# A change to a kernel

A Trainium2 kernel in raw Bass. Each change is traced through the code before it is run; then its result is given, and at the end why.

## The inputs

From the reference program:

~~~python
D_MODEL = 1024
BATCH = 1
SEQ = 512
DEPTH = 1
CHUNK = 64
D_MIX = D_MODEL
HEAD_DIM = 64
RWKV_DIM = D_MIX // 4
RWKV_HEADS = RWKV_DIM // HEAD_DIM
RWKV_W_LORA = 64
RWKV_A_LORA = 64
RWKV_G_LORA = 128
RWKV_GN_EPS = 64e-5
POOL_DIM = D_MIX // 4
POOL_WINDOWS = (2, 4, 8, 16)
POOL_GROUP = POOL_DIM // len(POOL_WINDOWS)
FOX_DIM = D_MIX - RWKV_DIM - POOL_DIM
FOX_HEADS = FOX_DIM // HEAD_DIM
QUERY_BLOCK = 128
N_EXPERTS = 32
TOP_K = 4
D_FF = D_MODEL
SWIGLU_LIMIT = 7.0
SWIGLU_ALPHA = 1.702
EXPERT_BLOCK = 128
NORM_EPS = 1e-6
RWKV_IN = 3 * RWKV_DIM + RWKV_W_LORA + RWKV_A_LORA + RWKV_G_LORA
FOX_IN = 3 * FOX_DIM + FOX_HEADS
P_IN = RWKV_IN + POOL_DIM + FOX_IN
kernel_name = "hybrid_rwkv7_pool_fox_moe_adaln"
_drawn_inputs = setup_inputs
def setup_inputs(seed: int = 0) -> dict:
    key = jax.random.key(seed)
    ks = iter(jax.random.split(key, 40))
    nrm = lambda shape, s: jax.random.normal(next(ks), shape, jnp.float32) * s
    L, D, E = DEPTH, D_MODEL, N_EXPERTS
    return {
        "x": nrm((BATCH, SEQ, D), 1.0),
        "c": nrm((BATCH, D), 1.0),
        "ada_w": nrm((L, D, 6 * D), 0.5 * D ** -0.5),
        "ada_b": nrm((L, 6 * D), 0.02),
        "norm1": 1.0 + nrm((L, D), 0.05),
        "w_in": nrm((L, D, P_IN), D ** -0.5),
        "w_out": nrm((L, D_MIX, D), D_MIX ** -0.5),
        "rwkv_mu": 0.5 + nrm((L, RWKV_IN), 0.1),
        "rwkv_w0": -2.5 + nrm((L, RWKV_DIM), 1.0),
        "rwkv_w_up": nrm((L, RWKV_W_LORA, RWKV_DIM), 0.5 * RWKV_W_LORA ** -0.5),
        "rwkv_a0": nrm((L, RWKV_DIM), 0.1),
        "rwkv_a_up": nrm((L, RWKV_A_LORA, RWKV_DIM), 0.5 * RWKV_A_LORA ** -0.5),
        "rwkv_g_up": nrm((L, RWKV_G_LORA, RWKV_DIM), RWKV_G_LORA ** -0.5),
        "rwkv_k_k": 0.85 + nrm((L, RWKV_DIM), 0.05),
        "rwkv_k_a": 1.0 + nrm((L, RWKV_DIM), 0.05),
        "rwkv_r_k": nrm((L, RWKV_HEADS, HEAD_DIM), 0.1),
        "rwkv_ln_w": 1.0 + nrm((L, RWKV_DIM), 0.05),
        "rwkv_ln_b": nrm((L, RWKV_DIM), 0.02),
        "pool_w": nrm((L, len(POOL_WINDOWS), POOL_GROUP, POOL_GROUP), POOL_GROUP ** -0.5),
        "pool_scale": 1.0 + nrm((L, POOL_DIM), 0.1),
        "fox_b_f": 2.0 + nrm((L, FOX_HEADS), 1.0),
        "norm2": 1.0 + nrm((L, D), 0.05),
        "router_w": nrm((L, D, E), D ** -0.5),
        "router_b": nrm((L, E), 0.01),
        "moe_w_gu": nrm((L, E, D, 2 * D_FF), D ** -0.5),
        "moe_b_gu": nrm((L, E, 2 * D_FF), 0.01),
        "moe_w_down": nrm((L, E, D_FF, D), D_FF ** -0.5),
        "moe_b_down": nrm((L, E, D), 0.01),
        "norm_f": 1.0 + nrm((D,), 0.05),
    }
def setup_inputs(seed=0):
    import zlib
    import numpy as np
    out = dict(_drawn_inputs(seed))
    spreads = {}
    factors = {'norm1': 3.493,
     'rwkv_w_up': 5.399,
     'rwkv_a0': 6.611,
     'rwkv_a_up': 2.755,
     'rwkv_k_k': 50.792,
     'rwkv_k_a': 5.164,
     'rwkv_ln_w': 38.089,
     'rwkv_ln_b': 64.0,
     'pool_scale': 2.946,
     'router_b': 46.776,
     'moe_b_gu': 64.0,
     'moe_b_down': 64.0,
     'norm2': 7.539}
    for name, (base, spread) in spreads.items():
        noise = np.random.default_rng([zlib.crc32(name.encode()), seed]).standard_normal(out[name].shape)
        drawn = base * np.exp(spread * noise) if base else spread * noise
        out[name] = __import__('jax').numpy.asarray(drawn.astype(out[name].dtype))
    for name, factor in factors.items():
        out[name] = (out[name] * factor).astype(out[name].dtype)
    return out
~~~

## The kernel

This version passes the check below. Parts that the changes do not touch are left out, as marked.

~~~python
from contextlib import ExitStack
import numpy as np
import concourse.bass as bass
from concourse import mybir
F32 = mybir.dt.float32
F32R = mybir.dt.float32r
BF16 = mybir.dt.bfloat16
I32 = mybir.dt.int32
U32 = mybir.dt.uint32
ALU = mybir.AluOpType
ACT = mybir.ActivationFunctionType
AX_X = mybir.AxisListType.X
P = 128
D = 1024
S = 512
KT = D // P
TT = S // P
HD = 64
# ... lines 19 to 22 left out
NC = S // CHUNK
POOL_WINDOWS = (2, 4, 8, 16)
PAD = max(POOL_WINDOWS)
FOX = 512
FH = FOX // HD
# ... lines 28 to 33 left out
E = 32
# ... lines 35 to 42 left out
SM = HD ** -0.5
ADA_BLOCKS = 6 * D // 512
ADA_FIRST = 2 * D // 512
LEVELS = 6
CHUNKS = 12
RAW_SLOTS = 8
# ... lines 49 to 55 stand in the diff
           "v": "A", "pz": "A", "f": "AD", "pm": "A", "trAV": "A", "trBK": "D",
           "MP": "AD", "NP": "D", "M": "D", "T": "A", "XA": "D", "XB": "D", "NV": "A", "W": "A",
           "QY": "AD", "GH": "A"}
JOB_BANKS = 3
def plan():
# ... lines 61 to 63 left out
    steps += [("q", n) for n in range(4)]
    steps += [("lora", n) for n in range(6)]
    steps += [("k", n) for n in range(4)]
# ... lines 67 to 74 stand in the diff
    for q in range(2):
        for j in range(2):
            t = 2 * q + j
            solve += [(kind, t, par) for kind in ("MP", "M", "NP") for par in range(2)]
        for lv in range(1, LEVELS):
            solve += [("T", 2 * q + j, lv) for j in range(2)]
            for j in range(2):
                if lv < LEVELS - 1:
                    solve.append(("XA", 2 * q + j, lv))
                solve.append(("XB", 2 * q + j, lv))
        for kind in ("NV", "W", "QY"):
            solve += [(kind, 2 * q + j) for j in range(2)]
        solve += [("GH", 2 * q + j, cc) for j in range(2) for cc in range(2)]
# ... lines 88 to 91 left out
    done = early
    placed = 0
    for n, s in enumerate(solve):
        steps.append(s)
# ... lines 96 to 105 stand in the diff
STEPS = plan()
JOBS = [s for s in STEPS if s[0] not in ("fox", "acc")]
JOB = {s: n for n, s in enumerate(JOBS)}
def reads_through(engine, job):
    return sum(engine in READERS[s[0]] for s in JOBS[:JOB[job] + 1])
def build(nc, a, out):
    with ExitStack() as ctx:
        def sb(name, shape, dt=F32):
# ... lines 114 to 120 stand in the diff
            if hi <= FV_LO:
# ... lines 122 to 128 stand in the diff
        causal = sb("causal", [P, P], BF16)
        lvl = sb("lvl", [P, LEVELS, P])
# ... lines 131 to 137 stand in the diff
        g_up = sb("g_up", [P, RW])
        pool_w = sb("pool_w", [P, CT, HD])
        cT = sb("cT", [P, KT])
        cs = sb("cs", [P, KT])
        rcnt = sb("rcnt", [P, CT, PAD])
        fix = sb("fix", [P, PAD])
# ... lines 144 to 150 stand in the diff
        bsel = sb("bsel", [P, E], BF16)
        sel = sb("sel", [P, 1], F32R)
        sat = sb("sat", [P, 1])
        iotaE = sb("iotaE", [P, E])
        iotaJ = sb("iotaJ", [P, MAXOV])
        zeroE = sb("zeroE", [P, E])
# ... lines 157 to 160 left out
        tok = sb("tok", [P, NB], U32)
        icol = [sb(f"icol{s}", [P, 1], U32) for s in range(2)]
        gates = sb("gates", [P, TT, TOPK])
# ... lines 164 to 169 stand in the diff
        R3 = lambda off, x, y: Rc(off, off + x * y).rearrange("p (x y) -> p x y", x=x)
        blk = [W3(4096 * s, KT, 512) for s in range(2)]
        def pair(off):
# ... lines 173 to 175 left out
        QT = W3(8192, CT, S)
        Yin = W3(9216, CT, S)
# ... lines 178 to 180 left out
        Bt = W3(18432, CT, S)
        Kt = W3(19456, CT, S)
        Kh = W3(20480, CT, S)
        Bh = W3(21504, CT, S)
        L = W3(22528, CT, S)
        WG = W3(23552, 2, S)
# ... lines 187 to 189 left out
        lnY, lnC, lnS = [W3(1024 * n, CT, S) for n in range(3)]
        mod = [Rc(D * n, D * n + D) for n in range(6)]
        gT = R3(0, CT, S)
        rkv = R3(1024, CT, S)
        condB = R3(6144, KT, P)
# ... lines 195 to 209 stand in the diff
        fmin = Rc(24736, 25248)
        zraw = Rc(23584, 24612).rearrange("p (b t) -> p b t", b=2)
        MU, W0, A0, KK_, KA, RK, LNW, LNB, PSC = 0, 8, 10, 12, 14, 16, 18, 20, 22
        rw_sb = R3(6144, KT, E)
        rb = Rc(6400, 6432)
        lgs = R3(6432, TT, E)
        top = R3(6560, TT, 8)
        idxu = R3(6592, TT, 8).bitcast(U32)
        idxf = R3(6624, TT, 8)
        maskb = Rc(6656, 6720).bitcast(BF16).rearrange("p (t e) -> p t e", t=TT)
        rank = Rc(6720, 6848)
        rge = Rc(6848, 6976)
        cnt = Rc(6976, 7008)
        ovf = Rc(7008, 7040)
        ovc = Rc(7040, 7072)
        slotf = Rc(7072, 7088)
        tf = Rc(7088, 7104)
        ovx = Rc(7104, 7120)
        gsum = Rc(7120, 7124)
        oh = Rc(24736, 25248).rearrange("p (t k e) -> p t k e", t=TT, k=TOPK)
        lane_oh = R3(17408, TT * TOPK, BLK)
        block_oh = R3(19456, TT * TOPK, NB)
        iotaL = Rc(14336, 14336 + BLK)
        iotaB = Rc(14336 + BLK, 14336 + BLK + NB)
        tokf = Rc(14592, 14592 + TT)
        braw = R3(17408, 2, 512)
        gm = R3(22528, TT, E)
        gmT = Rc(22656, 23168)[0:E, :]
        norm2B = Rc(14336, 15360)
        xi = Wt[:, 0:P].bitcast(I32)
        yi = Wt[:, P:2 * P].bitcast(I32)
        h2_d = nc.dram_tensor("h2_rows", (S, D), F32, kind="Internal").ap()
# ... lines 242 to 249 stand in the diff
        bias_in = sem("bias_in")
        bias2_in = sem("bias2_in")
# ... lines 252 to 279 left out
        kk_unit = sem("kk_unit")
        elem_pool = sem("elem_pool")
# ... lines 282 to 287 stand in the diff
        fox_mx = sem("fox_mx")
        fox_ex = sem("fox_ex")
        fox_nm = sem("fox_nm")
        fox_tr = sem("fox_tr")
        fox_pa = sem("fox_pa")
        fox_pd = sem("fox_pd")
        fox_pv = sem("fox_pv")
        fox_oe = sem("fox_oe")
# ... lines 296 to 386 left out
        def _(sp):
# ... lines 388 to 390 left out
            for n, (kind, c) in enumerate(BLOCKS):
# ... lines 392 to 400 left out
                else:
                    sp.dma_start(dst[:, :, 0:256], win_v[:, :, COL_POOL:COL_POOL + 256]).then_inc(blk_in[n % 2], 16)
                    sp.dma_start(dst[:, :, 256:256 + FH], win_v[:, :, COL_F:COL_F + FH]).then_inc(blk_in[n % 2], 16)
            sp.dma_start(Rc(2 * D, LATE), a["ada_b"][0, 2 * D:LATE].partition_broadcast(P)).then_inc(bias2_in, 16)
            sp.dma_start(Rc(LATE, 6 * D), a["ada_b"][0, LATE:6 * D].partition_broadcast(P)).then_inc(bias2_in, 16)
# ... lines 406 to 420 left out
            sp.wait_ge(fox_oe, 4)
# ... lines 422 to 435 left out
        def _(pool):
            n_chain = [0]
            def link(ins):
                n_chain[0] += 1
                ins.then_inc(pool_chain, 1)
                pool.wait_ge(pool_chain, n_chain[0])
            g = nc.gpsimd
            link(g.memset(ident[:], 0.0))
            link(g.affine_select(out=ident[:], in_=ident[:], compare_op=ALU.not_equal, fill=1.0, base=0,
                                 pattern=[[-1, P]], channel_multiplier=1))
            link(g.memset(strict[:], 0.0))
            link(g.affine_select(out=strict[:], in_=strict[:], compare_op=ALU.is_ge, fill=1.0, base=0,
                                 pattern=[[-1, P]], channel_multiplier=1))
            link(g.tensor_copy(strictb[:], strict[:]))
            link(g.memset(onesb[:], 1.0))
            link(g.memset(zeroE[:], 0.0))
            link(g.memset(epsc[:], NORM_EPS))
            link(g.memset(bsel[:], 0.0))
            for quad in range(4):
                link(g.affine_select(out=bsel[:], in_=bsel[:], compare_op=ALU.not_equal, fill=1.0, base=-E * quad,
                                     pattern=[[-1, E]], channel_multiplier=1))
            link(g.memset(sat[:], LIMIT))
            link(g.iota(iotaE[:], pattern=[[1, E]], base=0, channel_multiplier=0,
                        allow_small_or_imprecise_dtypes=True))
            link(g.iota(iotaJ[:], pattern=[[1, MAXOV]], base=0, channel_multiplier=0,
                        allow_small_or_imprecise_dtypes=True))
            link(g.iota(xi, pattern=[[0, P]], base=0, channel_multiplier=1))
            link(g.iota(yi, pattern=[[1, P]], base=0, channel_multiplier=0))
            link(g.memset(blockones[:], 0.0))
            for h in range(2):
                link(g.memset(blockones[HD * h:HD * h + HD, HD * h:HD * h + HD], 1.0))
            link(g.memset(causal[:], 0.0))
# ... lines 468 to 475 stand in the diff
            link(g.iota(rcnt[:], pattern=[[0, CT], [1, PAD]], base=1, channel_multiplier=0,
                        allow_small_or_imprecise_dtypes=True))
# ... lines 478 to 482 left out
            pool.dma_start(y_d[E * BLK:NB * BLK, :].rearrange("(b p) d -> p b d", p=P),
                           zero_src.unsqueeze(1).to_broadcast([P, MAXOV, D])).then_inc(y_zero, 16)
            for ct in range(CT):
# ... lines 486 to 489 left out
                n = S + PAD
# ... lines 491 to 508 left out
            for q in range(2):
                for j in range(2):
# ... lines 511 to 513 left out
                    g.tensor_tensor(X[j], X[j], bc(ident[:]), ALU.add).then_inc(solve_pool, 1)
                    g.tensor_tensor(XT[j], XT[j], bc(ident[:]), ALU.add).then_inc(solve_pool, 1)
# ... lines 516 to 525 left out
        def _(act):
            n_chain = [0]
            def link(ins):
                n_chain[0] += 1
                ins.then_inc(act_chain, 1)
                act.wait_ge(act_chain, n_chain[0])
            s = nc.scalar
            with nc.allow_non_contiguous_dma(reason="per-channel parameters, one column each"):
# ... lines 534 to 541 left out
                act.dma_start(cols[0:FH, 24:25], a["fox_b_f"].rearrange("o f -> f o")).then_inc(small_in, 16)
            act.dma_start(up[0:HD, :], a["rwkv_w_up"][0]).then_inc(small_in, 16)
            act.dma_start(up[HD:P, :], a["rwkv_a_up"][0]).then_inc(small_in, 16)
# ... lines 545 to 547 left out
            act.dma_start(Rc(0, 2 * D), a["ada_b"][0, 0:2 * D].partition_broadcast(P)).then_inc(bias_in, 16)
# ... lines 549 to 551 left out
            for t in range(TT):
                if t >= 2:
                    act.wait_ge(sq_done, t - 1)
                s.activation(htmp[:, t % 2, :], x_sb[:, t, :], ACT.Square,
                             accum_out=ss[:, t:t + 1]).then_inc(sq_done, 1)
            act.wait_ge(ms_rdy, 1)
            s.activation(rstd[:], rstd[:], ACT.Sqrt).then_inc(rms_rdy, 1)
# ... lines 559 to 584 stand in the diff
                if kind == "lora" and step[1] == 0:
                    act.wait_ge(shifted, 7)
                    s.activation(WG[0:HD, 0, :], WG[0:HD, 0, :], ACT.Tanh).then_inc(lora_in, 1)
# ... lines 588 to 595 left out
                if kind == "pz" and step[1] == 0:
                    for ct in range(CT):
                        act.wait_ge(logs, ct + 1)
                        job_done(act, ("rk", ct))
                        s.activation(AR[:, ct, 1, :], L[:, ct, :], ACT.Exp)
                        s.activation(AR[:, ct, 0, :], AR[:, ct, 0, :], ACT.Exp)
                        s.activation(Kt[:, ct, :], L[:, ct, :], ACT.Exp, scale=-1.0)
                        s.activation(Kh[:, ct, :], Kh[:, ct, :], ACT.Exp)
                        s.activation(gam[:, ct, :], L[:, ct, :].rearrange("p (c s) -> p c s", s=CHUNK)[:, :, CHUNK - 1],
                                     ACT.Exp).then_inc(exps, 1)
# ... lines 606 to 644 left out
                elif kind == "MP":
                    t, par = step[1], step[2]
# ... lines 647 to 657 left out
                elif kind == "QY":
                    t = step[1]
                    ins = s.activation(Yin[:, :, P * t:P * t + P],
                                       b.rearrange("p (c w t) -> p c w t", c=CT, w=2)[:, :, 1, :], ACT.Copy)
                elif kind == "GH":
                    t, cc = step[1], step[2]
                    act.wait_ge(y_zero, 16)
                    ins = s.activation(GH[:, :, 2 * t + cc, :], b[:, 0:RW].rearrange("p (x m) -> p x m", x=CT), ACT.Copy)
                ins.then_inc(act_read, 1)
                if kind == "f":
                    act.wait_ge(act_read, reads_through("A", step))
                    link(s.activation(fln[0:FH, :], fln[0:FH, :], ACT.Exp, scale=-1.0))
                    s.activation(fln[0:FH, :], fln[0:FH, :], ACT.Ln, bias=1.0).then_inc(f_ln, 1)
# ... lines 671 to 676 left out
            for ct in range(CT):
                act.wait_ge(y_scl, ct + 1)
                s.activation(lnC[:, ct, :], lnC[:, ct, :], ACT.Identity, scale=cols[:, LNW + ct:LNW + ct + 1],
                             bias=cols[:, LNB + ct:LNB + ct + 1]).then_inc(y_aff, 1)
        @block.vector
        def _(dve):
            n_chain = [0]
            def link(ins):
                n_chain[0] += 1
                ins.then_inc(dve_chain, 1)
# ... lines 687 to 692 stand in the diff
            ge = [Wt[:, (3 + n) * P:(4 + n) * P] for n in range(LEVELS + 1)]
            for n in range(LEVELS + 1):
                link(v.scalar_tensor_tensor(out=ge[n], in0=xf, scalar=float(1 << n), in1=strict[:],
                                            op0=ALU.is_ge, op1=ALU.mult))
            for n in range(LEVELS):
                link(v.tensor_tensor(lvl[:, n, :], ge[n], ge[n + 1], ALU.subtract))
            link(v.tensor_tensor(strict[:], strict[:], ge[LEVELS], ALU.subtract))
            link(v.tensor_tensor(incl[:], strict[:], ident[:], ALU.add))
            link(v.tensor_scalar(lvl0T[:], xf, 1.0, None, ALU.is_equal))
            link(v.tensor_tensor(lvl0T[:], lvl0T[:], lvl[:, 0, :], ALU.subtract))
            for ct in range(CT):
                for h in range(2):
                    w = float(POOL_WINDOWS[2 * ct + h])
                    link(v.tensor_scalar(rcnt[HD * h:HD * h + HD, ct, :], rcnt[HD * h:HD * h + HD, ct, :], w, None, ALU.min))
            link(v.reciprocal(rcnt[:], rcnt[:]))
# ... lines 708 to 710 left out
            v.tensor_copy(condB, cs[:].unsqueeze(2).to_broadcast([P, KT, P])).then_inc(cond_rdy, 1)
# ... lines 712 to 714 left out
            link(v.reciprocal(rstd[:], rstd[:]))
            z_dest = [rT[:, 0, :], rT[:, 1, :], kT[:, 0, :], kT[:, 1, :], vT[:, 0, :], vT[:, 1, :],
                      WG[:, 0, :], WG[:, 1, :]]
            bc2 = lambda m: m.unsqueeze(1).to_broadcast([P, 2, P])
# ... lines 719 to 747 stand in the diff
                    if (b, h) == (ADA_FIRST, 0):
                        link(v.memset(ones_row, 1.0))
# ... lines 750 to 804 left out
                if kind == "kkn":
# ... lines 806 to 813 left out
                    v.tensor_tensor(Kh[:, ct, :].rearrange("p (c s) -> p c s", s=CHUNK),
                                    Lc[:, :, CHUNK - 1:CHUNK].to_broadcast([P, NC, CHUNK]), Lc,
                                    ALU.subtract).then_inc(logs, 1)
# ... lines 817 to 837 left out
                elif kind == "MP":
                    t, par = step[1], step[2]
                    j = t % 2
                    bv = b.rearrange("p (h w t) -> p h w t", h=2, w=2)
                    v.tensor_tensor(par_heads(XT[j], par), bv[:, :, 0, :], bc2(lvl[:, 0, :]), ALU.mult)
                    ins = v.tensor_tensor(par_heads(PbT[j], par), bv[:, :, 1, :], bc2(incl[:]), ALU.mult)
# ... lines 844 to 846 left out
                elif kind == "NP":
                    t, par = step[1], step[2]
                    j = t % 2
                    bv = b.rearrange("p (h w t) -> p h w t", h=2, w=2)
                    v.tensor_tensor(par_heads(NT[j], par), bv[:, :, 0, :], bc2(strict[:]), ALU.mult)
                    ins = v.tensor_tensor(par_heads(PkT[j], par), bv[:, :, 1, :], bc2(incl[:]), ALU.mult)
# ... lines 853 to 858 left out
                elif kind == "QY":
                    t = step[1]
                    ts = slice(P * t, P * t + P)
                    ins = v.tensor_tensor(QT[:, :, ts], b.rearrange("p (c w t) -> p c w t", c=CT, w=2)[:, :, 0, :],
                                          AR[:, :, 1, ts], ALU.add)
                ins.then_inc(dve_read, 1)
                if kind == "f":
# ... lines 866 to 872 stand in the diff
                                               in1=AR[:, ct, 0, :], op0=ALU.mult, op1=ALU.mult).then_inc(elem_dve, 1)
                        v.tensor_tensor(AR[:, ct, 1, :], rT[:, ct, :], AR[:, ct, 1, :], ALU.mult)
# ... lines 875 to 877 left out
                if step in (("f", 0), ("trBK", TT - 1)):
                    ct = ("f", "trBK").index(kind)
                    dve.wait_ge(pool_sum, ct + 1)
                    for h in range(2):
                        hs = slice(HD * h, HD * h + HD)
                        tt = (tA, tB)[h][hs, :]
                        link(v.tensor_tensor(fix[hs, :], tt[:, PAD:2 * PAD], rcnt[hs, ct, :], ALU.mult))
                        link(v.tensor_tensor(fix[hs, :], fix[hs, :], pz[hs, ct, PAD:2 * PAD], ALU.subtract))
                        link(v.scalar_tensor_tensor(out=tt[:, PAD:PAD + S], in0=tt[:, PAD:PAD + S],
                                                    scalar=1.0 / POOL_WINDOWS[2 * ct + h], in1=pz[hs, ct, PAD:PAD + S],
                                                    op0=ALU.mult, op1=ALU.subtract))
                        last = v.tensor_copy(tt[:, PAD:2 * PAD], fix[hs, :])
# ... lines 890 to 894 left out
            for c in range(NC - 1):
                if c:
                    dve.wait_ge(st_new, c)
                for ct in range(CT):
                    ins = v.scalar_tensor_tensor(out=stmp[:, ct, :], in0=ST[:, ct, c, :], scalar=gam[:, ct, c:c + 1],
                                                 in1=GH[:, ct, c, HD:P], op0=ALU.mult, op1=ALU.add)
                link(ins)
                dve.wait_ge(st_mm, c + 1)
                v.tensor_tensor(ST[:, :, c + 1, :], ps[:, 5, 0:P].rearrange("p (x v) -> p x v", x=CT), stmp[:],
                                ALU.add).then_inc(st_new, 1)
            for ct in range(CT):
                dve.wait_ge(y_mm, 1)
                v.tensor_tensor(lnY[:, ct, :], ps[:, 3 + ct, :], Yin[:, ct, :], ALU.add).then_inc(y_sum, 1)
            for ct in range(CT):
                dve.wait_ge(mean_mm, ct + 1)
                v.scalar_tensor_tensor(out=lnC[:, ct, :], in0=ps[:, 6 + ct, :], scalar=-1.0 / HD, in1=lnY[:, ct, :],
                                       op0=ALU.mult, op1=ALU.add).then_inc(y_cen, 1)
            for ct in range(CT):
                dve.wait_ge(var_mm, ct + 1)
                v.tensor_scalar(lnY[:, ct, :], ps[:, 3 + ct, :], 1.0 / HD, GN_EPS, ALU.mult, ALU.add).then_inc(var_rdy, 1)
                dve.wait_ge(std_rdy, ct + 1)
                link(v.reciprocal(lnY[:, ct, :], lnY[:, ct, :]))
# ... lines 917 to 922 left out
        def _(pe):
            mm = nc.tensor.matmul
            def head(h):
                return HD * (h % 2), h // 2
            pe.wait_ge(cond_rdy, 1)
            pe.wait_ge(cst_dve, 1)
            for step in STEPS:
                kind = step[0]
# ... lines 931 to 970 stand in the diff
                    read_by(pe, JOBS[n - JOB_BANKS])
                b = job_bank(step)
                if kind == "ada" and step[1] >= ADA_FIRST:
                    pe.wait_ge(ada_acc, 2 * (step[1] - ADA_FIRST + 1))
                    ins = mm(b, ones_row, ada_half[1][:, KT // 2 - 1, :], start=True, stop=True)
                elif kind == "ada":
# ... lines 977 to 979 left out
                    for k in range(KT):
                        ins = mm(b, condB[:, k, :], w[:, k, :], start=(k == 0), stop=(k == KT - 1))
                elif kind == "hT":
                    t, half = step[1], step[2]
                    pe.wait_ge(h_add, t + 1)
                    for k in range(4):
                        ins = nc.tensor.transpose(b[:, P * k:P * k + P],
                                                  htmp[:, t % 2, P * (4 * half + k):P * (4 * half + k) + P], ident[:])
                elif kind in ("rw", "q", "k", "pz", "f"):
# ... lines 989 to 997 left out
                    rows = FH if kind == "f" else P
# ... lines 999 to 1024 left out
                elif kind == "pm":
                    ct = step[1]
                    pe.wait_ge(pooled, ct + 1)
                    for h in range(2):
                        hs = slice(HD * h, HD * h + HD)
# ... lines 1030 to 1042 left out
                else:
# ... lines 1044 to 1046 left out
                    if kind in ("MP", "NP"):
                        if t % 2 == 0 and kind == "MP" and step[2] == 0:
                            job_done(pe, ("f", 0))
                        for hh in range(2):
                            po, ct = head(2 * hh + step[2])
# ... lines 1052 to 1054 left out
                    elif kind == "M":
                        for hh in range(2):
                            po, ct = head(2 * hh + step[2])
# ... lines 1058 to 1086 left out
                    elif kind == "QY":
                        read_by(pe, ("W", t))
                        read_by(pe, ("NP", t, 1))
                        for h in range(RH):
                            po, ct = head(h)
# ... lines 1092 to 1096 left out
                    elif kind == "GH":
                        for h in range(RH):
                            po, ct = head(h)
# ... lines 1100 to 1108 left out
            pe.wait_ge(fox_oe, 4)
            pe.wait_ge(st_zero, 1)
            for c in range(NC):
                if c:
                    pe.wait_ge(st_new, c)
                if c < NC - 1:
                    for h in range(RH):
                        po, ct = head(h)
# ... lines 1117 to 1119 left out
                for h in range(RH):
                    po, ct = head(h)
# ... lines 1122 to 1124 left out
            for ct in range(CT):
                pe.wait_ge(y_sum, ct + 1)
                mm(ps[:, 6 + ct, :], blockones[:], lnY[:, ct, :], start=True, stop=True).then_inc(mean_mm, 1)
            for ct in range(CT):
                pe.wait_ge(y_sq, ct + 1)
                mm(ps[:, 3 + ct, :], blockones[:], lnS[:, ct, :], start=True, stop=True).then_inc(var_mm, 1)
# ... lines 1131 to 1161 left out
        def wait_used(eng, at, back=0):
# ... lines 1163 to 1178 left out
        def load(sp, e, c, at, first=False):
# ... lines 1180 to 1189 left out
        def split_hi(act, at, first=False):
# ... lines 1191 to 1195 left out
        def split_lo(dve, at):
            s = at[-1] % RAW_SLOTS
            wait_made(dve, hi_rdy, at)
            nc.vector.tensor_tensor(w_lo[:, s, :], w_raw[:, s, :], w_hi[:, at[-1] % HI_SLOTS, :].bitcast(F32),
                                    ALU.subtract).then_inc(lo_rdy, 1)
# ... lines 1201 to 1225 left out
        def _(pool):
# ... lines 1227 to 1242 left out
            nc.gpsimd.iota(tokf, pattern=[[P, TT]], base=0, channel_multiplier=1, **lax).then_inc(iota_rdy, 1)
# ... lines 1244 to 1269 left out
        def _(act):
# ... lines 1271 to 1273 left out
            s_.activation(bparts[:], braw[:], ACT.Copy).then_inc(bias_hi, 1)
            for t in range(TT):
                act.wait_ge(x2_rdy, t + 1)
                s_.activation(h2[t % 2], x2[:, t, :], ACT.Square, accum_out=ss[:, t:t + 1]).then_inc(sq2_done, 1)
# ... lines 1278 to 1284 left out
                s_.activation(h2T, ps[:, 4:6, :].rearrange("p b (k t) -> p (b k) t", k=4), ACT.Copy).then_inc(h2t_ev, 1)
            act.wait_ge(gdif_rdy, 1)
            s_.activation(gates[:], gates[:], ACT.Exp).then_inc(gexp_rdy, 1)
            act.wait_ge(gm_dif, 1)
            s_.activation(gm, gm, ACT.Exp).then_inc(gm_exp, 1)
            s_.activation(sat[:], sat[:], ACT.Sigmoid, scale=ALPHA).then_inc(sat_rdy, 1)
# ... lines 1291 to 1294 left out
            def xt_evac(n, e):
                act.wait_ge(xt_mm, n + 1)
                s_.activation(sel[:], bsel[:, bass.ds(e, 1)], ACT.Copy).then_inc(sel_rdy, 1)
# ... lines 1298 to 1304 left out
            def y_store(n, s, dn_end, stored):
# ... lines 1306 to 1308 left out
                s_.activation(ysb[s].rearrange("p (b c) -> p b c", b=2), ps[:, 6:8, :], ACT.Copy).then_inc(y_ev, 1)
# ... lines 1310 to 1316 left out
            s_.activation(gmT, ps[0:E, 6, :], ACT.Copy).then_inc(gmt_rdy, 1)
# ... lines 1318 to 1358 left out
            for t in range(TT):
                act.wait_ge(x3_rdy, t + 1)
                s_.activation(sq_junk[t % 2], comb[t % 2], ACT.Square, accum_out=ss[:, t:t + 1]).then_inc(sq3_done, 1)
                act.wait_ge(sq3_done, t + 1)
                s_.activation(rstd[:, t:t + 1], ss[:, t:t + 1], ACT.Sqrt, scale=1.0 / D, bias=epsc[:]).then_inc(rms3_rdy, 1)
# ... lines 1364 to 1369 left out
        def _(dve):
            n_chain = [0]
            def link(ins):
                n_chain[0] += 1
                ins.then_inc(dve_chain2, 1)
                dve.wait_ge(dve_chain2, n_chain[0])
# ... lines 1376 to 1381 left out
            for c in range(2):
                low = slice(64 * c + E, 64 * c + 2 * E)
                v.tensor_tensor(bparts[low, :, :], braw[low, :, :], bparts[low, :, :].bitcast(F32),
                                ALU.subtract).then_inc(bias_lo, 1)
# ... lines 1386 to 1458 left out
            v.tensor_copy(tok[:], ps[:, 6, 0:NB]).then_inc(tok_rdy, 1)
            v.tensor_tensor(gates[:], top[:, :, 0:TOPK], top[:, :, 0:1].to_broadcast([P, TT, TOPK]),
                            ALU.subtract).then_inc(gdif_rdy, 1)
            v.tensor_tensor(gm, lgs, top[:, :, 0:1].to_broadcast([P, TT, E]), ALU.subtract).then_inc(gm_dif, 1)
# ... lines 1463 to 1468 left out
            v.tensor_tensor(gm, gm, gsum[:].unsqueeze(2).to_broadcast([P, TT, E]), ALU.mult).then_inc(gm_rdy, 1)
            def swiglu(n, gu_end):
                wait_used(dve, gu_end)
                v.tensor_scalar(two(act_b), ps[:, 2:4, :], 1.0 - LIMIT, 1.0 + LIMIT, ALU.max, ALU.min).then_inc(up_rdy, 1)
# ... lines 1473 to 1479 left out
            def turned_lo(n, ev_sem, hi_part, lo_part, lo_sem):
                dve.wait_ge(ev_sem, n + 1)
                v.tensor_tensor(lo_part[:], ps[:, 4:6, :].rearrange("p b (k t) -> p (b k) t", k=4),
                                hi_part[:].bitcast(F32), ALU.subtract).then_inc(lo_sem, 1)
            def bias_down(t):
                dve.wait_ge(bd_mm, t + 1)
                v.tensor_tensor(two(gap[:, 1, :]), ps[:, 4:6, :], two(mod[5]), ALU.mult).then_inc(bd_ev, 1)
# ... lines 1487 to 1553 left out
        def _(pe):
            mm = nc.tensor.matmul
# ... lines 1556 to 1607 left out
            def bias(n):
# ... lines 1609 to 1614 left out
            def chunk(at, tiles, xh, xl, banks, bank0, first, last):
                hs, ls = at[-1] % HI_SLOTS, at[-1] % RAW_SLOTS
# ... lines 1617 to 1724 left out
~~~

## The check

Each version is built for the chip and then run in the instruction-level simulator with its race detector on. The run must end, and the outputs must be finite and agree with the reference within bounds. A version can fail by a data race, a semaphore race, a deadlock, NaN or inf, wrong values, a read of memory that it has not written, or a refusal by the build. The simulator fills memory that was never written with NaN and refuses most reads of bytes that still belong to an earlier tile.

## Change 1, to the kernel above

~~~diff
--- before.py
+++ after.py
@@ -49,7 +49,8 @@
 HI_SLOTS = 4
 CHW = 2 * F
 LATE = 5 * D
-FV_LO, FV_HI, R_END = 17408, 22528, 25248
+FV_LO, FV_HI, PZ_LO, R_END = 17408, 22016, 22528, 25248
+PAIRS = FH * TT // 2
 SMALL2 = 7
 LIMIT, ALPHA = 7.0, 1.702
 READERS = {"ada": "D", "hT": "A", "rw": "A", "q": "A", "lora": "A", "k": "A", "kkn": "A", "rk": "D",
@@ -67,8 +68,8 @@
     steps += [("kkn", ct) for ct in range(CT)] + [("rk", ct) for ct in range(CT)]
     steps += [("v", t) for t in range(TT)]
     steps += [("pz", 0), ("pz", 1), ("f", 0)]
-    units = FH * TT
-    early = 4
+    pairs = FH * TT // 2
+    early = 2
     steps += [("fox", u) for u in range(early)]
     steps += [("trAV", t) for t in range(TT)] + [("pm", 0)] + [("trBK", t) for t in range(TT)] + [("pm", 1)]
     solve = []
@@ -96,10 +97,10 @@
         if placed < len(late) and (n + 1) * (len(late) + 1) >= (placed + 1) * len(solve):
             steps += late[placed]
             placed += 1
-        while (done - early) * len(solve) < (n + 1) * (units + 3 - early):
+        while (done - early) * len(solve) < (n + 1) * (pairs + 2 - early):
             steps.append(("fox", done))
             done += 1
-    while done < units + 3:
+    while done < pairs + 2:
         steps.append(("fox", done))
         done += 1
     return steps
@@ -114,7 +115,7 @@
             return ctx.enter_context(nc.sbuf_tensor(name, shape, dt))
         def sem(name):
             return ctx.enter_context(nc.semaphore(name))
-        R1 = sb("R1", [P, FV_LO - LATE + R_END - FV_HI])
+        R1 = sb("R1", [P, FV_LO - LATE + R_END - PZ_LO])
         def Rc(lo, hi):
             if hi <= LATE:
                 return R0[:, lo:hi]
@@ -122,7 +123,7 @@
                 return R1[:, lo - LATE:hi - LATE]
             if hi <= FV_HI:
                 return R2[:, lo - FV_LO:hi - FV_LO]
-            return R1[:, lo - LATE - FV_HI + FV_LO:hi - LATE - FV_HI + FV_LO]
+            return R1[:, lo - LATE - PZ_LO + FV_LO:hi - LATE - PZ_LO + FV_LO]
         ident = sb("ident", [P, P])
         identb = sb("identb", [P, P], BF16)
         blockones = sb("blockones", [P, P])
@@ -131,7 +132,8 @@
         strict = sb("strict", [P, P])
         incl = sb("incl", [P, P])
         lvl0T = sb("lvl0T", [P, P])
-        negsel = sb("negsel", [8, 8])
+        negsel = sb("negsel", [HD, FH])
+        negr = sb("negr", [HD, FH], F32R)
         scanmask = sb("scanmask", [P, S], BF16)
         cols = sb("cols", [P, 25])
         up = sb("up", [P, RW])
@@ -144,7 +146,7 @@
         ss = sb("ss", [P, TT])
         rstd = sb("rstd", [P, TT])
         gam = sb("gam", [P, CT, NC])
-        fmx = sb("fmx", [P, 8])
+        fmx = sb("fmx", [P, 16])
         stmp = sb("stmp", [P, CT, HD])
         strictb = sb("strictb", [P, P], BF16)
         onesb = sb("onesb", [P, P], BF16)
@@ -164,6 +166,7 @@
         carried = sb("carried", [P, 2])
         early = ExitStack()
         R2 = early.enter_context(nc.sbuf_tensor("R2", [P, FV_HI - FV_LO], F32))
+        cumr = early.enter_context(nc.sbuf_tensor("cumr", [P, S], F32R))
         R0 = early.enter_context(nc.sbuf_tensor("R0", [P, LATE], F32))
         Wt = early.enter_context(nc.sbuf_tensor("Wt", [P, 24576], F32))
         W3 = lambda off, x, y: Wt[:, off:off + x * y].rearrange("p (x y) -> p x y", x=x)
@@ -195,15 +198,15 @@
         x_sb = R3(7168, TT, D)
         rT, kT, vT, aT = [R3(7168 + 1024 * n, CT, S) for n in range(4)]
         hT = R3(11264, KT, S)
-        Pm = R3(11264, 3, S)
+        Pm = [Rc(11264 + 512 * n, 11776 + 512 * n) for n in range(3)] + [Rc(6272, 6784)]
         PT = R3(12800, 2, S)
         tA = Rc(14304, 14832)
         tB = Rc(14832, 15360)
         fq = R3(15360, 4, S)
         fk = R3(17408, 4, S)
         fv = R3(19456, TT, FOX)
-        cum = Rc(21504, 22016)
-        fln = Rc(22016, 22528)
+        cum = Rc(12800, 13312)
+        fln = Rc(21504, 22016)
         pz = R3(22528, CT, S + PAD)
         pmix = R3(22528, CT, S)
         ST = Rc(23584, 24736).rearrange("p (x c v) -> p x c v", x=CT, c=9)
@@ -242,8 +245,10 @@
         y_d = nc.dram_tensor("y_rows", (NB * BLK, D), F32, kind="Internal").ap()
         ps = ctx.enter_context(nc.psum_tensor("ps", [P, 8, 512], F32))
         job_bank = lambda job: ps[:, JOB[job] % JOB_BANKS, :]
-        fox_s = lambda u: ps[:, 3 + u % 2, :]
-        fox_t = lambda u: ps[:, 5 + u % 2, :]
+        fox_s = lambda p, par: ps[:, 3 + 2 * (p % 2) + par, :]
+        fox_p = lambda p, par: Pm[2 * (p % 2) + par]
+        fox_c = lambda p, n, par: fmx[:, 8 * (p % 2) + 2 * n + par:8 * (p % 2) + 2 * n + par + 1]
+        fox_c2 = lambda p, n: fmx[:, 8 * (p % 2) + 2 * n:8 * (p % 2) + 2 * n + 2]
         fox_o = ps[:, 7, :]
         x_in = sem("x_in")
         small_in = sem("small_in")
@@ -282,6 +287,7 @@
         pool_sum = sem("pool_sum")
         pooled = sem("pooled")
         f_ln = sem("f_ln")
+        cum_sc = sem("cum_sc")
         cum_rdy = sem("cum_rdy")
         solve_pool = sem("solve_pool")
         fox_sc = sem("fox_sc")
@@ -468,8 +474,10 @@
             link(g.affine_select(out=causal[:], in_=causal[:], compare_op=ALU.is_ge, fill=-1e30, base=0,
                                  pattern=[[-1, P]], channel_multiplier=1))
             link(g.memset(negsel[:], 0.0))
-            link(g.affine_select(out=negsel[:], in_=negsel[:], compare_op=ALU.not_equal, fill=-1.0 / SM, base=0,
-                                 pattern=[[-1, 8]], channel_multiplier=1))
+            for part in range(2):
+                link(g.affine_select(out=negsel[:], in_=negsel[:], compare_op=ALU.not_equal, fill=-1.0 / SM,
+                                     base=-32 * part, pattern=[[-1, FH]], channel_multiplier=1))
+            link(g.tensor_copy(negr[:], negsel[:]))
             link(g.tensor_copy(identb[:], ident[:]))
             link(g.memset(scanmask[:], 1.0))
             link(g.memset(scanmask[:].rearrange("p (c s) -> p c s", s=CHUNK)[:, :, 0:1], 0.0))
@@ -559,26 +567,26 @@
             for step in STEPS:
                 kind = step[0]
                 if kind == "fox":
-                    u = step[1]
-                    if u < FH * TT:
-                        n = P * (u % TT + 1)
-                        act.wait_ge(fox_mx, u + 1)
-                        if u >= 3:
-                            act.wait_ge(fox_tr, u - 2)
-                        s.activation(Pm[:, u % 3, 0:n], fox_s(u)[:, 0:n], ACT.Exp, scale=SM,
-                                     bias=fmx[:, 4 * (u % 2) + 1:4 * (u % 2) + 2],
-                                     accum_out=fmx[:, 4 * (u % 2) + 2:4 * (u % 2) + 3]).then_inc(fox_ex, 1)
-                    v = u - 2
-                    if 0 <= v < FH * TT and v % 2 == 0:
+                    p = step[1]
+                    if p < PAIRS:
+                        n = P * (p % TT + 1)
+                        act.wait_ge(fox_mx, p + 1)
+                        if p >= 2:
+                            act.wait_ge(fox_tr, p - 1)
+                        for par in range(2):
+                            s.activation(fox_p(p, par)[:, 0:n], fox_s(p, par)[:, 0:n], ACT.Exp, scale=SM,
+                                         bias=fox_c(p, 1, par), accum_out=fox_c(p, 2, par)).then_inc(fox_ex, 1)
+                    v = p - 1
+                    if 0 <= v < PAIRS:
                         n = P * (v % TT + 1)
                         act.wait_ge(fox_tr, v + 1)
-                        if v >= 2:
-                            act.wait_ge(fox_pv, v - 1)
-                        s.activation(PT[:, v % 2, 0:n], fox_t(v)[:, 0:n], ACT.Copy).then_inc(fox_pa, 1)
-                    w = u - 3
-                    if w >= 0 and w % (2 * TT) == 2 * TT - 1:
+                        if v:
+                            act.wait_ge(fox_pv, v)
+                        s.activation(PT[:, 0, 0:n], fox_s(v, 0)[:, 0:n], ACT.Copy).then_inc(fox_pa, 1)
+                    w = p - 2
+                    if w >= 0 and w % TT == TT - 1:
                         act.wait_ge(fox_pv, w + 1)
-                        s.activation(fq[:, w // (2 * TT), :], fox_o, ACT.Copy).then_inc(fox_oe, 1)
+                        s.activation(fq[:, w // TT, :], fox_o, ACT.Copy).then_inc(fox_oe, 1)
                     continue
                 if kind == "acc" or "A" not in READERS[kind]:
                     continue
@@ -687,6 +695,8 @@
                 dve.wait_ge(dve_chain, n_chain[0])
             v = nc.vector
             dve.wait_ge(cst_pool, 1)
+            link(v.tensor_copy(cumr[0:HD, :].rearrange("p (a b) -> p a b", b=E),
+                               zeroE[0:HD, :].unsqueeze(1).to_broadcast([HD, S // E, E])))
             link(v.tensor_tensor(xi, xi, yi, ALU.bitwise_xor))
             xf = Wt[:, 2 * P:3 * P]
             link(v.tensor_copy(xf, xi))
@@ -719,29 +729,28 @@
             for step in STEPS:
                 kind = step[0]
                 if kind == "fox":
-                    u = step[1]
-                    if u < FH * TT:
-                        n = P * (u % TT + 1)
-                        dve.wait_ge(fox_sc, u + 1)
-                        m = fmx[:, 4 * (u % 2):4 * (u % 2) + 4]
-                        link(v.reduce_max(m[:, 0:1], fox_s(u)[:, 0:n], AX_X))
-                        v.tensor_scalar(m[:, 1:2], m[:, 0:1], -SM, None, ALU.mult).then_inc(fox_mx, 1)
-                    w = u - 1
-                    if 0 <= w < FH * TT:
+                    p = step[1]
+                    w = p - 1
+                    if 0 <= w < PAIRS:
                         n = P * (w % TT + 1)
-                        m = fmx[:, 4 * (w % 2):4 * (w % 2) + 4]
-                        dve.wait_ge(fox_ex, w + 1)
-                        link(v.reciprocal(m[:, 3:4], m[:, 2:3]))
-                        v.tensor_scalar(Pm[:, w % 3, 0:n], Pm[:, w % 3, 0:n], m[:, 3:4], None,
-                                        ALU.mult).then_inc(fox_nm, 1)
-                    w = u - 2
-                    if 0 <= w < FH * TT:
+                        dve.wait_ge(fox_ex, 2 * w + 2)
+                        link(v.reciprocal(fox_c2(w, 3), fox_c2(w, 2)))
+                        for par in range(2):
+                            m = fox_p(w, par)[:, 0:n]
+                            v.tensor_scalar(m, m, fox_c(w, 3, par), None, ALU.mult).then_inc(fox_nm, 1)
+                    if p < PAIRS:
+                        n = P * (p % TT + 1)
+                        dve.wait_ge(fox_sc, p + 1)
+                        for par in range(2):
+                            ins = v.reduce_max(fox_c(p, 0, par), fox_s(p, par)[:, 0:n], AX_X)
+                        link(ins)
+                        v.tensor_scalar(fox_c2(p, 1), fox_c2(p, 0), -SM, None, ALU.mult).then_inc(fox_mx, 1)
+                    if 0 <= w < PAIRS:
                         n = P * (w % TT + 1)
-                        if w % 2:
-                            dve.wait_ge(fox_tr, w + 1)
-                            if w >= 2:
-                                dve.wait_ge(fox_pv, w - 1)
-                            v.tensor_copy(PT[:, w % 2, 0:n], fox_t(w)[:, 0:n]).then_inc(fox_pd, 1)
+                        dve.wait_ge(fox_tr, w + 1)
+                        if w:
+                            dve.wait_ge(fox_pv, w)
+                        v.tensor_copy(PT[:, 1, 0:n], fox_s(w, 1)[:, 0:n]).then_inc(fox_pd, 1)
                     continue
                 if kind == "acc":
                     b, h = step[1], step[2]
@@ -866,7 +875,11 @@
                     dve.wait_ge(f_ln, 1)
                     dve.wait_ge(dve_read, reads_through("D", step))
                     v.tensor_tensor_scan(out=cum[0:FH, :], data0=fmin[0:FH, :], data1=fln[0:FH, :], initial=0.0,
-                                         op0=ALU.add, op1=ALU.subtract).then_inc(cum_rdy, 1)
+                                         op0=ALU.add, op1=ALU.subtract).then_inc(cum_sc, 1)
+                    dve.wait_ge(cum_sc, 1)
+                    link(v.tensor_copy(cumr[0:FH, :], cum[0:FH, :]))
+                    v.tensor_tensor(cumr[32:32 + FH, :], cum[0:FH, :], cumr[0:FH, :].bitcast(F32),
+                                    ALU.subtract).then_inc(cum_rdy, 1)
                     for ct in range(CT):
                         dve.wait_ge(exps, ct + 1)
                         v.scalar_tensor_tensor(out=AR[:, ct, 0, :], in0=Bh[:, ct, :], scalar=-1.0,
@@ -931,40 +944,47 @@
                 if kind == "acc":
                     continue
                 if kind == "fox":
-                    u = step[1]
-                    if u < FH * TT:
-                        h, i = u // TT, u % TT
-                        po, ct = head(h)
+                    p = step[1]
+                    if p < PAIRS:
+                        c, i = p // TT, p % TT
                         n = P * (i + 1)
-                        if u == 0:
+                        if p == 0:
                             pe.wait_ge(cum_rdy, 1)
                             read_by(pe, ("v", TT - 1))
-                        if u >= 2:
-                            pe.wait_ge(fox_ex, u - 1)
-                        o = fox_s(u)[:, 0:n]
-                        mm(o, fq[po:po + HD, ct, P * i:P * i + P], fk[po:po + HD, ct, 0:n], start=True, stop=False)
-                        mm(o, negsel[:, h:h + 1].to_broadcast([8, P]), cum[0:FH, 0:n], start=False, stop=False)
-                        mm(o[:, n - P:n], identb[:], causal[:], start=False, stop=True).then_inc(fox_sc, 1)
-                    w = u - 2
-                    if 0 <= w < FH * TT:
-                        pe.wait_ge(fox_nm, w + 1)
-                        if w >= 2:
-                            pe.wait_ge(fox_pd if w % 2 else fox_pa, w // 2)
-                        for kt in range(w % TT + 1):
-                            ins = nc.tensor.transpose(fox_t(w)[:, P * kt:P * kt + P],
-                                                      Pm[:, w % 3, P * kt:P * kt + P], ident[:])
+                        if p >= 2:
+                            pe.wait_ge(fox_pa, p - 1)
+                            pe.wait_ge(fox_pd, p - 1)
+                        for par in range(2):
+                            hs = slice(HD * par, HD * par + HD)
+                            mm(fox_s(p, par)[:, 0:n], fq[hs, c, P * i:P * i + P], fk[hs, c, 0:n], start=True, stop=False)
+                        for par in range(2):
+                            h = 2 * c + par
+                            mm(fox_s(p, par)[:, 0:n], negr[:, h:h + 1].to_broadcast([HD, P]), cumr[0:HD, 0:n],
+                               start=False, stop=False)
+                        for par in range(2):
+                            ins = mm(fox_s(p, par)[:, n - P:n], identb[:], causal[:], start=False, stop=True)
+                        ins.then_inc(fox_sc, 1)
+                    w = p - 2
+                    if 0 <= w < PAIRS:
+                        c, i = w // TT, w % TT
+                        pe.wait_ge(fox_pa, w + 1)
+                        pe.wait_ge(fox_pd, w + 1)
+                        if c and i == 0:
+                            pe.wait_ge(fox_oe, c)
+                        for kt in range(i + 1):
+                            for par in range(2):
+                                h = 2 * c + par
+                                ins = mm(fox_o[HD * par:HD * par + HD, P * i:P * i + P], fv[:, kt, HD * h:HD * h + HD],
+                                         PT[:, par, P * kt:P * kt + P], start=(kt == 0), stop=(kt == i))
+                        ins.then_inc(fox_pv, 1)
+                    w = p - 1
+                    if 0 <= w < PAIRS:
+                        pe.wait_ge(fox_nm, 2 * w + 2)
+                        for par in range(2):
+                            for kt in range(w % TT + 1):
+                                ins = nc.tensor.transpose(fox_s(w, par)[:, P * kt:P * kt + P],
+                                                          fox_p(w, par)[:, P * kt:P * kt + P], ident[:])
                         ins.then_inc(fox_tr, 1)
-                    w = u - 3
-                    if 0 <= w < FH * TT:
-                        h, i = w // TT, w % TT
-                        po, ct = head(h)
-                        pe.wait_ge(fox_pd if w % 2 else fox_pa, w // 2 + 1)
-                        if ct and w % (2 * TT) == 0:
-                            pe.wait_ge(fox_oe, ct)
-                        for kt in range(i + 1):
-                            ins = mm(fox_o[po:po + HD, P * i:P * i + P], fv[:, kt, HD * h:HD * h + HD],
-                                     PT[:, w % 2, P * kt:P * kt + P], start=(kt == 0), stop=(kt == i))
-                        ins.then_inc(fox_pv, 1)
                     continue
                 n = JOB[step]
                 if n >= JOB_BANKS:
~~~

### Trace

1. The hunks, in order.
 - Constants: `FV_HI` 22528→22016, new `PZ_LO` = 22528, `PAIRS` = 16.
 - `plan`: 2 early fox steps, 18 in total (`pairs + 2`).
 - `R1` size and the last branch of `Rc` now use `PZ_LO`.
 - `negsel` [64, 8]; new `negr` (F32R); `fmx` [P, 16]; new `cumr` [P, 512] F32R.
 - `Pm` becomes four slots, the fourth at 6272:6784; `cum` moves to 12800:13312, `fln` to 21504:22016.
 - `fox_s(p, par)` is on banks 3 to 6; `fox_t` is gone; helpers `fox_p`, `fox_c`, `fox_c2`.
 - New semaphore `cum_sc`.
 - Pool fills `negsel`/`negr`; DVE zeroes `cumr[0:64]`.
 - ACT, DVE and PE fox bodies handle pairs of heads.
 - The scan on DVE is followed by a high/low split of `cum` into `cumr`.

2. Address map. `R1` has 17408-5120+25248-22528 = 15008 words, as before. `pz` at 22528 maps to 22528-5120-22528+17408 = 12288, just past the first part of `R1`. `R2` has 4608 words and ends at 22016. `fv` ends at 21504 and `fln` at 22016, so both fit. No printed `Rc` range touches 22016:22528 now. `lane_oh`, `block_oh` and `braw` start at or above 17408; `lane_oh` ends at 19456 and `braw` at 18432, and `NB` of `block_oh` is unprinted.

3. Space. `R2` loses 2048 bytes and `cumr` adds 2048. `negr` adds 32 and `fmx` 32; `negsel` keeps 32 bytes per partition. Growth is 64 bytes. The five big tensors take 60032+18432+2048+20480+98304 = 199296 bytes. The printed small ones add roughly 12 KiB against the about 208 KiB that the Trainium skill's SBUF page gives as usable. The full total cannot be formed with declarations left out; 64 bytes is a small risk.

4. Does `cum` at 12800 hit live data? `hT` covers 11264:15360 and `PT` 12800:13824. DVE writes `cum` after `f_ln`, which follows ACT's read of job ("f", 0), which follows the last PE matmul on `hT`; the v and pz matmuls are earlier on PE, and the skill's TensorE page says matmuls complete in program order. `PT` is first written after `fox_tr` 1, which lies behind `cum_rdy`, and `cum_rdy` rides on the last instruction that reads `cum`. Closed in both directions.

5. Does the fourth `Pm` slot hit live data? 6272:6784 is inside `condB` (6144:7168). By that name PE reads `condB` only in ada blocks below `ADA_FIRST` = 4; later blocks use `ones_row` and `ada_half`. The slot's first write is the exp of p=1, par=1, after `fox_mx` 2, after `fox_sc` 2, behind those matmuls on PE. Where `ones_row` and `ada_half` lie is left out; the start at 6144+128 is consistent with a 128-wide row being kept there, but that is not established. `rw_sb` and `rb` are loaded on SP behind its wait for `fox_oe` 4, and `lgs` is second phase.

6. The split. Pool writes -8 where p-col = 0 and where p-32-col = 0, so rows h and 32+h of column h. `negr` is copied inside the Pool constants chain. PE waits for `cst_dve`. DVE zeroes `cumr[0:64]` from `zeroE` after `cst_pool`, as 16 by 32 = 512 columns. Then rows 0:8 take rounded `cum` after `cum_sc` 1, `link` waits, and rows 32:40 take `cum - cumr`. Both inputs start at partition 0, one quadrant, and only the output starts at 32, so the Vector hang rule about two inputs does not apply. All 64 rows are written before `cum_rdy`. The product is -8*(high+low), the old term. Zero rows of `negr` meet zero rows of `cumr`, so no NaN enters.

7. Operand legality of `negr[:, h:h+1].to_broadcast([HD, P])` in F32R: both operands are F32R tensors written under that dtype, K=64 at partition 0, N at most 512, output in one bank. The Trainium skill does not say anything against a zero step in the stationary operand. Nothing printed refuses it, but it is a residual build risk.

8. Row tiles. Does par=1 meet the same-bank row-tile collision? Scores par=1 use rows 64:128 into bank 4; the decay par=1 uses rows 0:64 into bank 4. The skill's PSUM page warns of row tiles overlapping in one bank. Between them sits the decay of par=0, on rows 0:64 and bank 3. It separates them by a full matmul on the row group that the later one needs, and PE completes in order. That is spacing rather than a semaphore. The old code had the two adjacent for odd heads and in the same order, so the spacing has grown. Residual, not a found failure.

9. p=0. PE: scores to banks 3 and 4, `fox_sc`=1. DVE: two `reduce_max` into `fmx` columns 0 and 1, `link` on the second; Vector is a strict FIFO, so that completion covers the first. Then columns 2:4 get -SM*max, `fox_mx`=1. ACT: two exps write `Pm[0]`, `Pm[1]` and sums in columns 4, 5; `fox_ex`=2.

10. p=1. PE: scores to banks 5, 6, then waits for `fox_nm` 2. DVE: `fox_ex` 2, reciprocal to 6:8, two normalisations, `fox_nm`=2, then maxima of p=1, then waits for `fox_tr` 1. PE transposes into banks 3, 4, whose scores were already read by both exps. ACT: exp p=1, then PT[0] after `fox_tr` 1. DVE copies bank 4 to PT[1]. Engines touch different banks. No wait looks ahead.

11. p=5. PE waits `fox_pa`, `fox_pd` >= 4, meaning pair 3 is out of banks 5, 6. PV of pair 3 needs 4 and 4, `fox_pv`=4. Transposes of pair 4 need `fox_nm` 10. ACT exp p=5 needs `fox_mx` 6 and `fox_tr` 4, so pair 3's transposes have read `Pm[2]`, `Pm[3]`. PT[0] for pair 4 needs `fox_tr` 5 and `fox_pv` 4; the latter precedes PE's transposes. Then `fox_oe` for w=3 needs `fox_pv` 4, giving 1. At p=6, PE's PV of pair 4 waits for `fox_oe` 1: supplied in ACT step 5. No cycle.

12. Statistics reuse: DVE writes bias columns for p only after `fox_ex` 2p, so exp p-2 has read them. ACT rewrites sums for p after `fox_mx` p+1, behind DVE's reciprocal of p-2. Ordered.

13. PV flags. Par 0 writes partitions 0:64 and par 1 writes 64:128 of bank 7, so the two interleaved groups sit in different quadrants, and the skill's PSUM page calls such groups independent. A later `start=True` for a new i clears bits of finished columns, not their data.

14. p=17, the last: PE does PV(15) only, `fox_pv`=16. ACT w=15, 15%4=3: `fox_oe`=4. PE, SP waits for 4 are met. Banks 3 to 6 are then free, since PV(15) required both PT copies. `fq[:, c]` is overwritten after all its scores, since PV follows them on PE.

15. Removed waits on `fox_t` parity went with `fox_t`; its role is taken by the `p - 1` waits. Each fox semaphore is still raised only by compute instructions of one engine, so its thresholds are unambiguous.

16. Forecast: no printed path fails. The riskiest new access is the exp of p into `Pm` slots shared with pair p-2, closed by `act.wait_ge(fox_tr, p - 1)`; next is `cum` over `hT`, closed by `f_ln`. What remains is the unseen home of `ada_half`/`ones_row`, the 64 bytes, and F32R legality.

Verdict before the run: it passes the check (chance of passing: 82 in 100).

### Result

The version failed with a data race.

~~~text
PsumBankConflict: PSUM bank conflict (core 0): PE WRITE(ps) and the earlier PE WRITE(ps) both use PSUM bank 4, partitions 0-31, and nothing orders them: the earlier instruction is PE instruction #260 and engine PE is only synchronized with PE instructions through #258. PSUM collision: two Tensor Engine matmuls from different row tiles (stationary operands at SBUF partitions 64 and 0, tiling mode 64x128) write the same PSUM bank quadrant (partitions 0-127 and 0-127) without ordering. The PE array runs different row tiles of one tiling mode concurrently; on trn2 this is NRT error 1004 (PSUM_COLLISION) at 4 or more fp32 columns per matmul and silently wrong sums at 1-2 columns.
Prior Instruction I-1881 :  PE Matmult out=[dt.float32@ps_set+2048:[[4096, 128], [1, 128]]] in=[dt.float32@R2_set+294912:[[4608, 64], [1, 128]], dt.float32@R1_set+970752:[[15008, 64], [1, 128]]] start_tensor_calc=True stop_tensor_calc=False tile_size=(64, 128) tile_position=(64, 0) 
Current Instruction I-1883 :  PE Matmult out=[dt.float32@ps_set+2048:[[4096, 128], [1, 128]]] in=[dt.float32r@cumr_set:[[512, 64], [1, 128]], dt.float32r@negr_set+1:[[8, 64], [0, 128]]] start_tensor_calc=False stop_tensor_calc=False tile_size=(64, 128) tile_position=(0, 0) 
~~~

## Trying a fix

Step 8 names this pair: I-1881, the par=1 score at tile (64, 0), and I-1883, its decay at tile (0, 0), both mode 64x128, bank 4. One repair is to take the decay out of the score's tiling mode; a decay contraction over P rows, padded with zeros, needs no extra cum copies.

~~~diff
--- before.py
+++ after.py
@@ -133,6 +133,6 @@
         incl = sb("incl", [P, P])
         lvl0T = sb("lvl0T", [P, P])
-        negsel = sb("negsel", [HD, FH])
-        negr = sb("negr", [HD, FH], F32R)
+        negsel = sb("negsel", [P, FH])
+        negr = sb("negr", [P, FH], F32R)
         scanmask = sb("scanmask", [P, S], BF16)
         cols = sb("cols", [P, 25])
@@ -696,6 +696,6 @@
             v = nc.vector
             dve.wait_ge(cst_pool, 1)
-            link(v.tensor_copy(cumr[0:HD, :].rearrange("p (a b) -> p a b", b=E),
-                               zeroE[0:HD, :].unsqueeze(1).to_broadcast([HD, S // E, E])))
+            link(v.tensor_copy(cumr[:].rearrange("p (a b) -> p a b", b=E),
+                               zeroE[:].unsqueeze(1).to_broadcast([P, S // E, E])))
             link(v.tensor_tensor(xi, xi, yi, ALU.bitwise_xor))
             xf = Wt[:, 2 * P:3 * P]
@@ -960,5 +960,5 @@
                         for par in range(2):
                             h = 2 * c + par
-                            mm(fox_s(p, par)[:, 0:n], negr[:, h:h + 1].to_broadcast([HD, P]), cumr[0:HD, 0:n],
+                            mm(fox_s(p, par)[:, 0:n], negr[:, h:h + 1].to_broadcast([P, P]), cumr[:, 0:n],
                                start=False, stop=False)
                         for par in range(2):
~~~

The decay now spans all 128 rows, as the causal matmul does, so it is no second 64-row tile of the scores' mode. Rows 64:128 of `negr` and `cumr` are zero, so the sums stay the same and nothing unwritten is read. Per-partition space is unchanged. The risk is that the checker also objects to a change of tiling mode, or that a later fault in `ones_row` or precision was hidden. Chance of passing: 84 in 100.

The patched version passed the check.

The run confirms that the check accepts a decay contraction over P rows between the two 64-row scores and the 128-row causal matmul, with right values; it was not run on a chip. The patch cures the fault. It gives up the possible overlap of the par=0 decay with the par=1 score. A semaphore wait between the par=1 score and its decay would be another place to mend. No hunk was tested alone.

## Why change 1 failed

The deciding rule is in the message and on the Trainium skill's PSUM page: different row tiles of one tiling mode may run together and must not write the same quadrant of one bank without synchronization. Before the change the decay contracted 8 rows against the score's 64, so the two likely ran in different tiling modes. The hazard is real on trn2: the page measured error 1004 at 4 or more columns. Whether the two overlap at this exact spacing on a chip was not measured.

The trace in hindsight. Step 8 reached the exact pair and closed it wrongly. It said that the par=0 decay "separates them by a full matmul on the row group that the later one needs, and PE completes in order". The par=0 decay does not even use the row group of the earlier writer, 64:128. Completion in order does not prevent overlap either: the TensorE page states in-order completion alongside concurrent row tiles with starts about 4 ns apart, and the PSUM page asks for synchronization.

Step 8 also leaned on the old code having the pair adjacent, and on the spacing having grown. Spacing was not what protected it. The old decay used `negsel[:, h:h + 1].to_broadcast([8, P])` and `cum[0:FH, 0:n]`; widening it to `HD` rows gave it the score's mode. The printed shapes showed that both now contract 64 rows from different start partitions, and the patched version changes just that.

Step 16's statement that no printed path fails falls with it, and its riskiest access was the wrong one.

To carry over. When a change alters the contraction rows or the start partition of a matmul that writes a bank, compare its row tile and tiling mode with those of the neighbouring writers of the same bank and quadrants: start partitions 0 and 64 in one 64x128 mode need synchronization, and neither queue order nor spacing supplies it.
